# A change to a kernel

A Trainium2 kernel in Tile. Each change is traced through the code before it is run; then its result is given, and at the end why.

## The inputs

From the reference program:

~~~python
D_MODEL = 1024
BATCH = 1
SEQ = 1024
DEPTH = 1
HEAD_DIM = 64
N_HEADS = 4
BRANCH_W = N_HEADS * HEAD_DIM
N_BRANCH = 4
Q_BLOCK = 128
CMP_BLOCK = 32
SEL_BLOCK = 64
SEL_TOPK = 16
NSA_WINDOW = 512
SWA_WINDOW = 128
SWA_KV_HEADS = 2
RET_CHUNK = 128
RMS_EPS = 1e-6
LN_EPS = 1e-5
NEG_INF = -1e30
TINY = 1e-30
FORCED_SCORE = 1e4
IN_WIDTHS = (
    BRANCH_W, 6 * HEAD_DIM, 3 * N_HEADS, BRANCH_W,
    BRANCH_W, SWA_KV_HEADS * HEAD_DIM, SWA_KV_HEADS * HEAD_DIM, BRANCH_W,
    BRANCH_W, BRANCH_W, BRANCH_W, BRANCH_W,
    BRANCH_W, BRANCH_W, BRANCH_W, BRANCH_W,
)
IN_W = sum(IN_WIDTHS)
IN_OFFSETS = tuple(int(v) for v in np.cumsum(IN_WIDTHS)[:-1])
kernel_name = "hybrid_nsa_swa_stickbreak_retention"
_drawn_inputs = setup_inputs
def setup_inputs(seed: int = 0) -> dict:
    key = jax.random.key(seed)
    ks = jax.random.split(key, 14)
    D = D_MODEL
    f32 = jnp.float32
    def nrm(k, shape, fan):
        return jax.random.normal(k, shape, f32) * fan ** -0.5
    return {
        "x": jax.random.normal(ks[0], (BATCH, SEQ, D), f32),
        "c": jax.random.normal(ks[1], (BATCH, D), f32),
        "w_ada": nrm(ks[2], (DEPTH, D, 3 * D), D) * 0.5,
        "b_ada": 0.02 * jax.random.normal(ks[3], (DEPTH, 3 * D), f32),
        "norm_g": 1.0 + 0.05 * jax.random.normal(ks[4], (DEPTH, D), f32),
        "w_in": nrm(ks[5], (DEPTH, D, IN_W), D),
        "cmp_pos": 0.1 * jax.random.normal(ks[6], (DEPTH, 2, CMP_BLOCK, HEAD_DIM), f32),
        "cmp_w1": nrm(ks[7], (DEPTH, 2, CMP_BLOCK * HEAD_DIM, HEAD_DIM), CMP_BLOCK * HEAD_DIM),
        "cmp_w2": nrm(ks[8], (DEPTH, 2, HEAD_DIM, HEAD_DIM), HEAD_DIM),
        "sink": 0.5 * jax.random.normal(ks[9], (DEPTH, N_HEADS), f32),
        "w_merge": nrm(ks[10], (DEPTH, N_BRANCH, D, D), D),
        "w_br": nrm(ks[11], (DEPTH, N_BRANCH, BRANCH_W, D), BRANCH_W),
        "w_out": nrm(ks[12], (DEPTH, D, D), D),
        "final_g": 1.0 + 0.05 * jax.random.normal(ks[13], (D,), f32),
    }
def setup_inputs(seed=0):
    import zlib
    import numpy as np
    out = dict(_drawn_inputs(seed))
    spreads = {}
    factors = {'b_ada': 3.994, 'norm_g': 4.118, 'cmp_pos': 8.0, 'sink': 8.0}
    for name, (base, spread) in spreads.items():
        noise = np.random.default_rng([zlib.crc32(name.encode()), seed]).standard_normal(out[name].shape)
        drawn = base * np.exp(spread * noise) if base else spread * noise
        out[name] = jnp.asarray(drawn.astype(out[name].dtype))
    for name, factor in factors.items():
        out[name] = (out[name] * factor).astype(out[name].dtype)
    return out
~~~

## The kernel

This version passes the check below. Parts that the changes do not touch are left out, as marked.

~~~python
from contextlib import ExitStack
import numpy as np
import concourse.bass as bass
import concourse.tile as tile
from concourse import mybir
from concourse._compat import with_exitstack
F32 = mybir.dt.float32
F32R = mybir.dt.float32r
AF = mybir.ActivationFunctionType
ALU = mybir.AluOpType
PSUM = bass.MemoryType.PSUM
P = 128
S = 1024
D = 1024
NT = S // P
KC = D // P
# ... lines 17 to 27 left out
NV = 268
KB_ID, KB_DB, KB_ROW, KB_NS, KB_QS, KB_IS, KB_N = 0, 128, 384, 385, 393, 395, 399
KD_DM, KD_XI, KD_ZE, KD_N = 0, 512, 768, 772
KW_N = 672
def shape_constants():
# ... lines 33 to 51 left out
    for h in range(NH):
# ... lines 53 to 55 left out
        p, e = divmod(h, 2)
# ... lines 57 to 61 left out
    kw = np.zeros((P, KW_N), f)
    c = np.arange(640)
    d = i[:, None] + 512 - c[None, :]
    kw[:, :640] = np.where((d >= 0) & (d < 512), -d, NEG)
    c = np.arange(32)
    d = i[:, None] - 32 * (c[None, :] - 28) - 31
    kw[:, 640:] = np.where(d >= 0, -d, NEG)
    return kb, km, kd, ks, kw, g_chunk
G_CHUNK = shape_constants()[5]
def chunks(w):
    if w <= 512:
        return [(0, w)]
# ... lines 74 to 242 stand in the diff
    small = pool(ctx, "small", 4)
    wp = pool(ctx, "wp", 2)
    hp = ctx.enter_context(tc.tile_pool(name="hp", bufs=1))
    kbt = cst.tile([P, KB_N], F32, name="kbt")
    ident = kbt[:, KB_ID:KB_ID + P]
    identr = cst.tile([P, P], F32R, name="identr")
    maskr = cst.tile([P, P], F32R, name="maskr")
    mod = cst.tile([P, 24], F32, name="mod")
    silc = cst.tile([P, KC], F32, name="silc")
# ... lines 252 to 263 left out
    class Piece:
        def __init__(self, dma, split):
            self.dma, self.split, self.t = dma, split, None
    class Loads:
        def __init__(self):
            self.q, self.nd, self.ns = [], 0, 0
# ... lines 270 to 272 left out
                pc.t = wp.tile([P, 1024], F32, name=f"wst{self.nd}", tag="wst")
                pc.dma(pc.t)
                self.nd += 1
        def split_upto(self, n):
            while self.ns < n:
                self.dma_upto(self.ns + 1)
                pc = self.q[self.ns]
                pc.split(pc.t)
                self.ns += 1
                self.dma_upto(self.ns + 2)
    st = Loads()
# ... lines 284 to 289 left out
    class Item:
        def __init__(self, cost):
            self.cost, self.gen, self.after = cost, None, None
        def add(self, dma, split):
            st.q.append(Piece(dma, split))
            self.last = len(st.q)
    def add_item(cost):
        it = Item(cost)
        it.idx = len(items)
        items.append(it)
        return it
    def mtile_weights(it, srcs):
        def dma(t):
            o = 0
            v = t[:, :KC * P].rearrange("p (k c) -> p k c", c=P)
            for ap, n in srcs:
                sy.dma_start(v[:, :, o:o + n], ap)
                o += n
        def split(t):
            it.hi = wp.tile([P, KC, P], F32R, name=f"whi{it.idx}", tag="whi")
            it.lo = wp.tile([P, KC, P], F32R, name=f"wlo{it.idx}", tag="wlo")
            split_to(it.hi.rearrange("p k c -> p (k c)"), it.lo.rearrange("p k c -> p (k c)"), t[:, :KC * P], KC * P)
        it.add(dma, split)
    def win(o, n=P):
        return (w_in_v[:, :, o:o + n], n)
# ... lines 315 to 322 stand in the diff
            for d in it.gen():
                n += 1
                if n == it.mid and nxt is not None and nxt.gen is not None:
                    st.split_upto(nxt.last)
                yield d
            emitted.add(it)
    def mm3(ps, hi, lo, n0, first=True, last=True):
        sl = slice(n0, n0 + 512)
        for k in range(KC):
            yield [ps, hi, lo] if k == 0 else []
            te.matmul(ps, lhsT=hi[:, k, :], rhs=hh[:, k, sl], start=(k == 0), stop=False)
            te.matmul(ps, lhsT=hi[:, k, :], rhs=hl[:, k, sl], start=False, stop=False)
            te.matmul(ps, lhsT=lo[:, k, :], rhs=hh[:, k, sl], start=False, stop=(k == KC - 1))
    fstack = ctx.enter_context(ExitStack())
    fp = fstack.enter_context(tc.tile_pool(name="fp", bufs=1, side="right"))
    FA = fp.tile([P, 8, S], F32, name="FA")
    ac = ctx.enter_context(ExitStack())
    sp_pool = pool(ac, "sp", 4)
    pools = {"sp": sp_pool}
    def mitem(srcs, evac, done=None):
        it = add_item(10400.0)
        mtile_weights(it, srcs)
        it.mid = 8
# ... lines 346 to 349 left out
        def gen():
# ... lines 351 to 354 left out
        it.gen, it.halves = gen, halves
# ... lines 356 to 366 left out
    def ck_item(col, kk0, kk1, klo):
        def evac(ps, n):
            sl = slice(n * 512, n * 512 + 512)
            se.activation(kk0()[0:64, sl], ps[0:64], AF.Copy)
            se.activation(kk1()[64:128, sl], ps[64:128], AF.Copy)
            sy.dma_start(kk0()[64:128, sl].bitcast(F32), kk0()[0:64, sl].bitcast(F32))
            sy.dma_start(kk1()[0:64, sl].bitcast(F32), kk1()[64:128, sl].bitcast(F32))
            ve.tensor_tensor(klo()[0:64, sl], ps[0:64], kk0()[0:64, sl].bitcast(F32), ALU.subtract)
            ve.tensor_tensor(klo()[64:128, sl], ps[64:128], kk1()[64:128, sl].bitcast(F32), ALU.subtract)
        return mitem([win(col)], evac)
    def k2_item(srcs, kk0, ll0, kk1, ll1):
        def evac(ps, n):
            sl = slice(n * 512, n * 512 + 512)
            for a, b, kk, ll in ((0, 64, kk0(), ll0()), (64, 0, kk1(), ll1())):
                r, o = slice(a, a + 64), slice(b, b + 64)
                se.activation(kk[r, sl], ps[r], AF.Copy)
                ve.tensor_tensor(ll[r, sl], ps[r], kk[r, sl].bitcast(F32), ALU.subtract)
                sy.dma_start(kk[o, sl].bitcast(F32), kk[r, sl].bitcast(F32))
                sy.dma_start(ll[o, sl].bitcast(F32), ll[r, sl].bitcast(F32))
        return mitem(srcs, evac)
    def v_item(col, vout, tmp, is_d):
        def evac(ps, n):
            se.activation(tmp[:, n * 512:n * 512 + 512], ps, AF.Copy)
# ... lines 390 to 396 stand in the diff
                src = ps.rearrange("p (t c) -> p t c", c=P)
                if is_d:
                    se.activation(vout()[:, 4 * g:4 * g + 4, :], src, AF.Copy)
                else:
                    for e in range(2):
                        v = vout()[:, e, 4 * g:4 * g + 4, :]
                        se.activation(v[:, :, 0:64], src[:, :, 64 * e:64 * e + 64], AF.Copy)
                        ve.tensor_tensor(v[:, :, 64:128], src[:, :, 64 * e:64 * e + 64], v[:, :, 0:64].bitcast(F32), ALU.subtract)
        return mitem([win(col)], evac, done)
    def f_item(col, dst, scale):
        def evac(ps, n):
            se.activation(dst[:, n * 512:n * 512 + 512], ps, AF.Copy, scale=scale)
        return mitem([win(col)], evac)
    def z_item(col, y):
        def evac(ps, n):
            t = pools["t1"].tile([P, 512], F32, name=f"z{col}_{n}", tag="t1")
            sl = slice(n * 512, n * 512 + 512)
            se.activation(t, ps, AF.Tanh, scale=0.5)
            ve.scalar_tensor_tensor(t, t, 1.0, ps, op0=ALU.add, op1=ALU.mult)
            po.tensor_tensor(y[:, sl], y[:, sl], t, ALU.mult)
        return mitem([win(col)], evac)
    R = {}
    def rs(i):
# ... lines 420 to 458 left out
    def vab_gen():
        w = R["w"]
        whi = w[:, 0:8 * NV].rearrange("p (k c) -> p k c", c=NV)
        wlo = w[:, 8 * NV:16 * NV].rearrange("p (k c) -> p k c", c=NV)
# ... lines 463 to 478 left out
        ve.tensor_scalar(g, g, 1.0, None, op0=ALU.add)
        ve.reciprocal(g, g)
    it_v.gen = vab_gen
    it_aq = [None, None]
    it_aq[0] = q_item(A_Q, rs(AQ[0][0]), rs(AQ[0][1]), qs[0])
    W1S = (4, 5, 7, 4)
    def w1_load(i):
        t = Fs[W1S[i]].rearrange("p (r o) -> p r o", o=P)
        if i < 3:
            po.memset(t[0:64, :, 64:128], 0.0)
            po.memset(t[64:128, :, 0:64], 0.0)
        for j in range(2):
            b = slice(64 * j, 64 * j + 64)
            sy.dma_start(t[b, :, b], cmp_w1[0, j].rearrange("(r d) o -> d r o", d=HD)[:, 8 * i:8 * i + 8, :])
        return t
    def cmp_evac(ps, n):
        if n == 0:
            R["w1"] = [w1_load(i) for i in range(3)]
        ve.tensor_tensor(Fs[6][:, n * 512:n * 512 + 512].rearrange("p (c r) -> p c r", r=32),
                         ps.rearrange("p (c r) -> p c r", r=32),
                         post[:, None, :].to_broadcast([P, 16, 32]), ALU.add)
    def cmp_done():
# ... lines 501 to 516 stand in the diff
        ve.reciprocal(sg, sg)
        ve.tensor_tensor(sg, sg, o, ALU.mult)
        pk = pools["s"].tile([P, 512], F32, name="ckc", tag="s")
        pv = pools["s"].tile([P, 512], F32, name="cvc", tag="s")
        yield [pk, pv, sg]
        te.matmul(pk[0:64, 0:32], lhsT=w2t[0:64], rhs=sg[0:64], start=True, stop=True)
        te.matmul(pv[0:32, 0:64], lhsT=sg[64:128], rhs=w2t[64:128], start=True, stop=True)
        se.activation(kkc[0:64], pk[0:64, 0:32], AF.Copy)
        se.activation(kkc[64:128], pk[0:64, 0:32], AF.Copy)
        ve.tensor_tensor(llc[0:64], pk[0:64, 0:32], kkc[0:64].bitcast(F32), ALU.subtract)
        ve.tensor_tensor(llc[64:128], pk[0:64, 0:32], kkc[0:64].bitcast(F32), ALU.subtract)
        se.activation(vcr[:, 0:64], pv[0:32, 0:64], AF.Copy)
        ve.tensor_tensor(vcr[:, 64:128], pv[0:32, 0:64], vcr[:, 0:64].bitcast(F32), ALU.subtract)
        sy.dma_start(Fs[7][:, :KW_N], kw)
        sy.dma_start(Fs[6], ks)
    it_cmp = mitem([win(A_KC, 128)], cmp_evac, cmp_done)
    it_ak = k2_item([win(A_KS, 64), win(A_KW, 64)], rs(AK[0]), rs(AK[1]), rs(AK[2]), rs(AK[3]))
    it_aq[1] = q_item(A_Q + P, rs(AQ[1][0]), rs(AQ[1][1]), qs[1])
    it_zcd = [z_item(C_Z, Y["C", 0]), z_item(D_Z, Y["D", 0]), z_item(C_Z + P, Y["C", 1]), z_item(D_Z + P, Y["D", 1])]
    it_bq0 = q_item(B_Q, rs(BQ[0][0]), rs(BQ[0][1]), qs[0])
# ... lines 537 to 550 left out
    order = (it_first + it_c[0] + it_d[0] + it_c[1] + it_d[1] + [it_v, it_aq[0], it_ak, it_cmp, it_aq[1]] + it_zcd
# ... lines 552 to 554 left out
    it_v.after = "C1"
    it_cmp.after = "D1"
    it_bq0.after = "A0"
    it_bk.after = "A1"
# ... lines 559 to 561 left out
    M = {}
    wo_v = w_out[0].rearrange("(k p) c -> p k c", p=P)
    def wo_piece(it, half, j):
# ... lines 565 to 567 left out
        def split(t):
            hi, lo = M["wo"][half]
# ... lines 570 to 585 left out
    for i, br in enumerate("CDAB"):
        bi = "ABCD".index(br)
        wm_v = w_merge[0, bi].rearrange("(k p) c -> p k c", p=P)
        wb_v = w_br[0, bi].rearrange("(k p) c -> p k c", p=P)
        for m in range(8):
# ... lines 591 to 593 left out
            def gen(it=it, i=i, br=br, m=m):
# ... lines 595 to 597 left out
                last = i == 3 and m == 7
                ts = {}
                def out_part(n):
# ... lines 601 to 606 left out
                    t, acc = ts[n], M["acc"][:, m, sl]
# ... lines 608 to 634 left out
    n_mix = len(order)
    order = order + it_m + [it_w]
    for n, it in enumerate(order):
        it.idx = n
    pcs = st.q
    st.q = []
# ... lines 641 to 643 left out
    for it in items:
# ... lines 645 to 648 left out
    for it in items:
        st.q.extend(own[id(it)])
        it.last = len(st.q)
    xts = {}
    def load_x(t):
        xts[t] = sp_pool.tile([P, S], F32, name=f"xt{t}", tag="sp")
# ... lines 655 to 680 left out
    def finish_h(n):
        sl = slice(n * 512, n * 512 + 512)
        for k in range(KC):
            xn = FA[:, k, sl]
            if k % 2 == 0:
                ve.tensor_scalar(xn, xn, mod[:, 16 + k:17 + k], mod[:, k:k + 1], op0=ALU.mult, op1=ALU.add)
                ve.tensor_copy(hh[:, k, sl], xn)
                po.tensor_tensor(hl[:, k, sl], xn, hh[:, k, sl].bitcast(F32), ALU.subtract)
            else:
                se.activation(xn, xn, AF.Identity, scale=mod[:, 16 + k:17 + k], bias=mod[:, k:k + 1])
                se.activation(hh[:, k, sl], xn, AF.Copy)
                ve.tensor_tensor(hl[:, k, sl], xn, hh[:, k, sl].bitcast(F32), ALU.subtract)
    with ExitStack() as pc:
# ... lines 694 to 721 left out
        ve.tensor_scalar(e, e, 1.0, None, op0=ALU.add)
# ... lines 723 to 727 left out
        pm = ps_x.tile([P, 512], F32, name="pm", tag="pm", bufs=1)
        for t in range(4):
            for _ in norm_x(t, ps_x, "xp", lambda g: macc[2 + g]):
                pass
        for j in (0, 2, 1, 3):
            for k in range(KC):
                wt = px.tile([P, 512], F32, name=f"wad{j}_{k}", tag="wad")
                sy.dma_start(wt, w_ada[0, k * P:(k + 1) * P, j * 512:j * 512 + 512])
                if k == 0:
                    ve.tensor_scalar(macc[j], wt, silc[:, 0:1], None, op0=ALU.mult)
                else:
                    ve.scalar_tensor_tensor(macc[j], wt, silc[:, k:k + 1], macc[j], op0=ALU.mult, op1=ALU.add)
            for i in range(4):
                te.matmul(pm[:, 4 * j + i:4 * j + i + 1], lhsT=macc[j][:, i * P:(i + 1) * P], rhs=one, start=True, stop=True)
            if j == 2 or j == 3:
                o = 4 * (j - 2)
                for z in (o, o + 8):
                    ve.tensor_tensor(mod[:, z:z + 4], pm[:, z:z + 4], cols[:, 16 + z:20 + z], ALU.add)
                ve.scalar_tensor_tensor(mod[:, 16 + o:20 + o], mod[:, 8 + o:12 + o], 1.0, cols[:, 8 + o:12 + o],
                                        op0=ALU.add, op1=ALU.mult)
# ... lines 748 to 755 stand in the diff
        pt_pool = pool(ac, "pt", 3)
        yt_pool = pool(ac, "yt", 2)
        pools["t1"] = t1_pool
        pools["d"] = pool(ac, "ps_d", 2, space=PSUM)
        pools["s"] = pool(ac, "ps_s", 3, space=PSUM)
        pools["t"] = pool(ac, "ps_t", 2, space=PSUM)
        pools["y"] = pool(ac, "ps_y", 1, space=PSUM)
        RA = rp.tile([P, 5, S], F32R, name="RA")
        RV = rp.tile([P, 4, S], F32R, name="RV")
        RQ = [rp.tile([P, S], F32R, name=f"RQ{i}") for i in range(1)]
        RW = rp.tile([P, 2, S], F32R, name="RW")
        R["q"] = {0: RW[:, 0, :], 1: RW[:, 1, :], 11: RQ[0]}
        for i in range(5):
            R["q"][2 + i] = RA[:, i, :]
        for i in range(4):
            R["q"][7 + i] = RV[:, i, :]
        R["w"] = RA.rearrange("p a b -> p (a b)")
# ... lines 773 to 784 stand in the diff
                for bi, (yc, col, n, nk, v) in enumerate(blocks):
                    f = state[0]
                    state[0] = False
# ... lines 788 to 822 stand in the diff
            tmp = yt_pool.tile([P, 256], F32, name=f"yt{uid()}", tag="yt")
            se.activation(tmp[r, :n], y[o, ycol:ycol + n], AF.Copy)
            ve.tensor_tensor(dst[r, c0:c0 + n], y[r, ycol:ycol + n], tmp[r, :n], ALU.add)
        def c_units(p):
            kk = [slot(CK[p][0]), slot(CK[p][1])]
            klo = slot(CK[p][2])
            qq = [slot(CQ[p][0]), slot(CQ[p][1])]
            vv = R["v2"](CV[p])
            units = []
            for e in range(2):
                for m in range(4):
                    def front(res, e=e, m=m):
                        res["a"] = []
                        hr = slice(64 * e, 64 * e + 64)
                        for r in range(2):
# ... lines 838 to 840 left out
                            a = sp_pool.tile([P, S], F32, name=f"ca{uid()}", tag="sp")
                            res["a"].append(a)
                            carry = None
                            for c0, n in reversed(chunks(w)):
# ... lines 845 to 850 left out
                                l = t1_pool.tile([P, 512], F32, name=f"cl{uid()}", tag="t1")
# ... lines 852 to 859 left out
                                if c0 > 0:
                                    cy = small.tile([P, 1], F32, name=f"cy{uid()}", tag="cy")
# ... lines 862 to 865 left out
                    def back(res, e=e, m=m):
                        a0, a1 = res["a"]
                        y = pools["y"].tile([P, 512], F32, name=f"cy{uid()}", tag="y")
                        groups = []
                        for j in range(0, 2 * m, 2):
                            groups.append([(0, [a0[:, b * P:(b + 1) * P], a1[:, b * P:(b + 1) * P]], P, vv[:, e, b, :])
                                           for b in (j, j + 1)])
                        b = 2 * m
                        groups.append([(0, [a0[:, b * P:(b + 1) * P], a1[:, b * P:(b + 1) * P]], P, vv[:, e, b, :]),
                                       (P, [a1[:, (b + 1) * P:(b + 2) * P]], P, vv[:, e, b + 1, :])])
                        yield from pv_blocks(y, groups, True, True)
                        y_out(y, (Y["C", p], 2 * m * P), e, 0, 256)
                    units.append((front, back))
            return units
        def d_units(p):
# ... lines 881 to 885 left out
            units = []
            for n in range(NT):
                bl = slice(n * P, (n + 1) * P)
                def front(res, n=n, bl=bl):
                    sp = [pools["s"].tile([P, 512], F32, name=f"ds{uid()}", tag="s") for _ in range(2)]
                    yield sp
                    for e in range(2):
                        b = slice(64 * e, 64 * e + 64)
                        te.matmul(sp[e][:, 0:P], lhsT=DK[b, bl], rhs=DQ[b, bl], start=True, stop=True)
                    t = pools["t"].tile([P, 512], F32, name=f"dt{uid()}", tag="t")
                    yield [t]
                    te.transpose(t[:, 0:P], DK[:, bl], ident)
                    w = t1_pool.tile([P, 512], F32, name=f"dw{uid()}", tag="t1")
                    for e in range(2):
                        ve.tensor_tensor(w[:, e * P:(e + 1) * P], sp[e][:, 0:P], dm[:, e * P:(e + 1) * P], ALU.mult)
                        se.activation(w[:, 256 + 64 * e:320 + 64 * e], t[:, 64 * e:64 * e + 64], AF.Copy, scale=ze[:, e:e + 1])
                    po.tensor_tensor(w[:, 384:512], DQ[:, bl], xi, ALU.mult)
                    res["w"] = w
                def back(res, n=n, bl=bl):
# ... lines 905 to 920 left out
                    s6 = small.tile([P, 2, 6], F32, name=f"s6{uid()}", tag="s6")
                    mv = small.tile([P, 2, 2], F32, name=f"mv{uid()}", tag="mv")
                    rsd = small.tile([P, 2], F32, name=f"rs{uid()}", tag="rs")
# ... lines 924 to 929 left out
                    yt = yt_pool.tile([P, 256], F32, name=f"dyt{uid()}", tag="yt")
# ... lines 931 to 939 left out
        def a_units(p):
# ... lines 941 to 947 left out
            for i in range(NT):
# ... lines 949 to 954 left out
                    den = small.tile([P, 4], F32, name=f"den{uid()}", tag="den")
# ... lines 956 to 964 left out
                def front1(res, i=i, bl=bl):
                    w = (i + 1) * P
                    mx = small.tile([P, 8], F32, name=f"mx{uid()}", tag="mx")
                    segs = []
                    for e in range(2):
                        sps = sp_pool.tile([P, S], F32, name=f"as{uid()}", tag="sp")
                        init = -3e38
                        for c0, n in chunks(w):
# ... lines 973 to 976 left out
                            acc = mx[:, e:e + 1] if lastc else mx[:, 4 + e:5 + e]
# ... lines 978 to 984 left out
                def back1(res, i=i, bl=bl):
                    y = pools["y"].tile([P, 512], F32, name=f"ay{uid()}", tag="y")
                    ytile[i] = y
                    blocks = [(0, [res["p"][e][:, b * P:(b + 1) * P] for e in range(2)], P, v4[:, 0, b, :]) for b in range(i + 1)]
                    yield from pv_blocks(y, [blocks[j:j + 2] for j in range(0, len(blocks), 2)], True, False)
                def front2(res, i=i, bl=bl):
# ... lines 991 to 994 left out
                    mx = small.tile([P, 8], F32, name=f"mx{uid()}", tag="mx")
                    segw, segc = [], []
                    for e in range(2):
                        q = qq[e][:, bl]
                        sps = sp_pool.tile([P, S], F32, name=f"aw{uid()}", tag="sp")
# ... lines 1000 to 1003 left out
                        acc = mx[:, e:e + 1] if n == w else mx[:, 4 + e:5 + e]
# ... lines 1005 to 1021 left out
                def back2(res, i=i, bl=bl):
# ... lines 1023 to 1025 left out
                    blocks = [(0, [res["w"][e][:, b * P:(b + 1) * P] for e in range(2)], P, v4[:, 1, i - nb + 1 + b, :]) for b in range(nb)]
                    groups = [blocks[j:j + 2] for j in range(0, nb, 2)]
# ... lines 1028 to 1034 left out
        def b_units(p):
# ... lines 1036 to 1040 left out
            units = []
            for i in range(NT):
# ... lines 1043 to 1046 left out
                def front(res, i=i, bl=bl, w=w, k0=k0):
                    mx = small.tile([P, 8], F32, name=f"mx{uid()}", tag="mx")
                    den = small.tile([P, 4], F32, name=f"den{uid()}", tag="den")
                    sps = sp_pool.tile([P, S], F32, name=f"bs{uid()}", tag="sp").rearrange("p (e c) -> p e c", e=2)
                    ps = pools["s"].tile([P, 512], F32, name=f"bp{uid()}", tag="s")
                    po.tensor_copy(sps[:, :, w], sinks[:, 2 * p:2 * p + 2])
                    yield [ps]
                    for e in range(2):
                        o = ps[:, e * 256:e * 256 + w]
                        te.matmul(o, lhsT=qq[e][:, bl], rhs=kk[:, k0:k0 + w], start=True, stop=False)
                        te.matmul(o, lhsT=qq[e][:, bl], rhs=ll[:, k0:k0 + w], start=False, stop=True)
                    for e in range(2):
                        o = ps[:, e * 256:e * 256 + w]
                        ve.tensor_tensor_reduce(sps[:, e, :w], o, db[:, 256 - w:256], 1.0, sinks[:, 2 * p + e:2 * p + e + 1],
                                                ALU.add, ALU.max, mx[:, e:e + 1])
                    ve.tensor_tensor(mx[:, 0:2], mx[:, 0:2], ns, ALU.mult)
                    for e in range(2):
                        se.activation(sps[:, e, :w + 1], sps[:, e, :w + 1], AF.Exp, scale=SLOPES[2 * p + e], bias=mx[:, e:e + 1],
                                      accum_out=den[:, e:e + 1])
                    ve.tensor_scalar(den[:, 0:2], den[:, 0:2], TINY, None, op0=ALU.max)
                    ve.reciprocal(den[:, 0:2], den[:, 0:2])
                    for e in range(2):
                        po.tensor_scalar(sps[:, e, :w], sps[:, e, :w], den[:, e:e + 1], 1.0, op0=ALU.mult, op1=ALU.mult)
                    res["s"] = sps
                def back(res, i=i, nb=nb):
                    y = pools["y"].tile([P, 512], F32, name=f"by{uid()}", tag="y")
                    blocks = [(0, [res["s"][:, e, b * P:(b + 1) * P] for e in range(2)], P, v[:, i - nb + 1 + b, :]) for b in range(nb)]
                    yield from pv_blocks(y, [blocks], True, True)
                    for e in range(2):
                        y_out(y, (Y["B", p], i * P), e, e * P, P)
                units.append((front, back))
            return units
        def h_units():
            def front(t):
                def f(res):
                    yield from norm_x(t, pools["s"], "s", lambda g: t1_pool.tile([P, 512], F32, name=f"xq{t}_{g}", tag="t1"))
                    if t == 7:
                        finish_h(1)
                        sy.dma_start(DKST[:, :KD_N], kd)
                return f
            return [(front(t), lambda res: iter(())) for t in range(4, 8)]
        def lns(units):
            se.preload_act_table_set("natural_log_exp_and_others")
            return units
        groups = [
            ("H", [], h_units, 4),
            ("C0", it_c[0], lambda: lns(c_units(0)), 8),
            ("D0", it_d[0], lambda: d_units(0), 8),
            ("C1", it_c[1], lambda: lns(c_units(1)), 8),
            ("D1", it_d[1], lambda: d_units(1), 8),
            ("A0", [it_v, it_aq[0], it_ak, it_cmp], lambda: a_units(0), 16),
            ("A1", [it_aq[1]], lambda: a_units(1), 16),
# ... lines 1099 to 1105 stand in the diff
    with ExitStack() as mc:
        mp = mc.enter_context(tc.tile_pool(name="mp", bufs=1))
        M["tp"] = mc.enter_context(tc.tile_pool(name="mtp", bufs=4))
        pwp = mc.enter_context(tc.tile_pool(name="pwp", bufs=2))
        pools["g"] = mc.enter_context(tc.tile_pool(name="ps_g", bufs=3, space=PSUM))
        pools["p"] = mc.enter_context(tc.tile_pool(name="ps_p", bufs=3, space=PSUM))
        yh = mp.tile([P, 2, S], F32R, name="yh")
        yl = mp.tile([P, 2, S], F32R, name="yl")
        M["yh"], M["yl"], M["pw"] = yh, yl, {}
        def ysplit(br):
            for k in range(2):
                src = Y[br, k]
                for n in range(2):
                    sl = slice(n * 512, n * 512 + 512)
                    se.activation(yh[:, k, sl], src[:, sl], AF.Copy, scale=0.25)
                    ve.scalar_tensor_tensor(yl[:, k, sl], src[:, sl], 0.25, yh[:, k, sl].bitcast(F32),
                                            op0=ALU.mult, op1=ALU.subtract)
        M["ysplit"] = ysplit
        pst = {}
        def pw_dma(j):
            if j < 32:
                i, m = divmod(j, 8)
                bi = "ABCD".index("CDAB"[i])
# ... lines 1129 to 1131 left out
        def pwprep(j):
            if j < 32:
                t = pst.pop(j)
                hi = pwp.tile([P, 2, P], F32R, name=f"phi{j}", tag="phi")
                lo = pwp.tile([P, 2, P], F32R, name=f"plo{j}", tag="plo")
# ... lines 1137 to 1144 left out
        for _ in run_items(it_m[:24]):
# ... lines 1146 to 1156 left out
        for _ in g:
# ... lines 1158 to 1173 left out
    M["wo"].append([op.tile([P, KC, 512], F32R, name=f"wo1{v}") for v in "hl"])
    res = op.tile([P, NT, 512], F32, name="res")
    fgb = M["gacc"]
    ssq = op.tile([P, 8 * NT], F32, name="ssq")
    for ch in range(2):
        whi, wlo = M["wo"][ch]
# ... lines 1180 to 1210 left out
def kernel(**inputs):
# ... lines 1212 to 1217 left out
    arrays, args = {}, []
    consts = dict(zip(("kb", "km", "kd", "ks", "kw"), shape_constants()))
    for name in _INS + list(consts):
        a = _np.ascontiguousarray(consts[name] if name in consts else inputs[name])
        arrays[f"in_{name}_dram"] = a
        args.append(nc.dram_tensor(f"in_{name}_dram", a.shape, _mybir.dt.from_np(a.dtype), kind="ExternalInput").ap())
    for i, (shape, dtype) in enumerate(_OUTS):
        dt = _mybir.dt.from_np(_np.dtype(dtype))
        args.append(nc.dram_tensor(f"out_{i}_dram", shape, dt, kind="ExternalOutput").ap())
# ... lines 1227 to 1231 left out
~~~

## The check

Each version is built for the chip and then run in the instruction-level simulator with its race detector on. The run must end, and the outputs must be finite and agree with the reference within bounds. A version can fail by a data race, a semaphore race, a deadlock, NaN or inf, wrong values, a read of memory that it has not written, or a refusal by the build. The simulator fills memory that was never written with NaN and refuses most reads of bytes that still belong to an earlier tile. Tile gives a tile its slot at its first write; tiles of one tag take their slots in the order in which the code first writes them, while other ready work may be reordered; a deadlock over slots is found when the kernel is built.

## Change 1, to the kernel above

~~~diff
--- before.py
+++ after.py
@@ -74,169 +74,246 @@
     if w == 640:
         return [(0, 320), (320, 320)]
     return [(0, 512), (512, w - 512)]
-class Model:
-    LAT = 150.0
-    NAMES = ("xp", "d", "s", "t", "y", "sp", "t1", "hi", "lo", "whi", "wlo", "yt", "mx", "den", "s6", "mv", "rs", "cy", "sg")
+class Op:
+    __slots__ = ("eng", "calls", "dur", "lat", "preds", "succs", "new", "tiles", "prio", "start", "step", "acc")
+    def __init__(self, eng, prio, step):
+        self.eng, self.prio, self.step = eng, prio, step
+        self.calls, self.dur, self.lat = [], 0.0, 0.0
+        self.preds, self.succs, self.new, self.tiles, self.acc = set(), [], [], [], []
+class Program:
+    LAT = 180.0
     def __init__(self):
-        self.pe = 0.0
-        self.busy = {}
-        self.w = {}
-        self.r = {}
-        self.hist = {}
-    def key(self, ap):
-        return ap.tensor.name if isinstance(ap, bass.AP) else None
-    def ready(self, ap):
-        k = ap.tensor.name
-        return max(self.w.get(k, 0.0), self.r.get(k, 0.0)) + self.LAT
-    def slot(self, eng, at, dur):
-        b = self.busy.setdefault(eng, [])
-        while len(b) > 64:
-            b.pop(0)
-        t = at
-        for i, (s, e) in enumerate(b):
-            if t + dur <= s:
-                b.insert(i, (t, t + dur))
-                return t + dur
-            t = max(t, e)
-        b.append((t, t + dur))
-        return t + dur
-    def cost(self, eng, name, out, ins):
+        self.on = False
+        self.ops, self.hist, self.tile_of, self.tags = [], {}, {}, {}
+        self.step, self.rank = 0, 0
+        self.bulk = False
+    def new_tile(self, ap, tag, bufs):
+        t = {"tag": tag, "left": 0, "end": 0.0, "idx": None, "pre": not self.on}
+        self.tile_of[ap.tensor.name] = t
+        g = self.tags.setdefault(tag, {"bufs": bufs, "tiles": [], "next": 0, "ends": []})
+        g["tiles"].append(t)
+    @staticmethod
+    def box(ap):
+        stride, n = ap.ap[0]
+        if str(ap.space) == bass.MemoryType.PSUM:
+            return ap.tensor.name, 0, 128, 0, 1 << 30
+        p0, f0 = divmod(ap.offset, stride)
+        lo = hi = f0
+        for st, k in ap.ap[1:]:
+            if st > 0:
+                hi += st * (k - 1)
+            else:
+                lo += st * (k - 1)
+        return ap.tensor.name, p0, p0 + n, lo, hi + 1
+    def cost(self, eng, name, out, ins, kw):
         n = 1
         for d in out.shape[1:]:
             n *= d
         psum = any(str(a.space) == bass.MemoryType.PSUM for a in ins + [out])
+        if eng == "pe":
+            m = kw["rhs"] if "rhs" in kw else out
+            n = 1
+            for d in m.shape[1:]:
+                n *= d
+            if "rhs" in kw and m.dtype == F32:
+                return max(214.0, n * 1.668)
+            return max(107.0, n * 0.4167)
         if eng == "act":
-            return (52 if psum else 93) + 0.833 * max(n, ins[0].shape[-1])
+            return (52 if psum else 93) + 0.833 * max(n, ins[0].shape[-1] if ins else 0)
         if eng == "dve":
             fast = not psum and name in ("tensor_scalar", "tensor_copy")
             return 70 + n * (0.6 if fast else 1.04)
-        if name == "tensor_scalar":
-            return 70 + 1.2 * n
-        return 100 + 2.25 * n
-    def note(self, eng, name, args, kw):
+        if eng == "pool":
+            return 70 + 1.2 * n if name == "tensor_scalar" else 100 + 2.25 * n
+        return 60.0
+    def note(self, eng, name, fn, args, kw):
         aps = [a for a in list(args) + list(kw.values()) if isinstance(a, bass.AP)]
-        if not aps:
-            return
-        out, ins = aps[0], aps[1:]
-        outs = [out] + ([kw["accum_out"]] if "accum_out" in kw else [])
+        out, ins = (aps[0], aps[1:]) if aps else (None, [])
+        outs = [out] if aps else []
+        if "accum_out" in kw:
+            outs.append(kw["accum_out"])
         if name == "tensor_tensor_reduce":
-            outs.append(ins.pop())
-        if eng == "pe":
-            n = 1
-            for d in kw.get("rhs", out).shape[1:]:
-                n *= d
-            dur = max(107.0, n * 0.4167)
-            if "rhs" in kw and kw["rhs"].dtype == F32:
-                dur = max(214.0, n * 1.668)
-            start = self.pe
-            end = self.pe = start + dur
+            outs.append(ins[-1])
+        last = self.ops[-1] if self.ops else None
+        if eng == "pe" and last is not None and last.eng == "pe" and last.step == self.step:
+            op = last
         else:
-            at = max([self.w.get(self.key(a), 0.0) for a in ins + outs] + [self.r.get(self.key(a), 0.0) for a in outs])
-            end = self.slot(eng, at + self.LAT, self.cost(eng, name, out, ins))
-        for a in ins:
-            k = self.key(a)
-            if k in self.w:
-                self.r[k] = max(self.r.get(k, 0.0), end)
-        for a in outs:
-            k = self.key(a)
-            if k in self.w:
-                self.w[k] = max(self.w[k], end)
-    def new(self, ap, tag, bufs):
-        h = self.hist.setdefault(tag, [])
-        h.append(ap.tensor.name)
-        self.w[h[-1]] = 0.0
-        if len(h) > bufs:
-            o = h[-1 - bufs]
-            self.w[h[-1]] = max(self.w[o], self.r.get(o, 0.0))
+            self.rank += 1
+            op = Op(eng, (self.bulk == (eng == "pe"), self.rank), self.step)
+            self.ops.append(op)
+        i = len(self.ops) - 1
+        op.calls.append((fn, args, kw))
+        if name == "dma_start":
+            op.dur, op.lat = 60.0, 2500.0
+        elif aps:
+            op.dur += self.cost(eng, name, out, ins, kw)
+        else:
+            op.dur += 1300.0
+        for w, ap in [(False, a) for a in ins] + [(True, a) for a in outs]:
+            if str(ap.space) == bass.MemoryType.DRAM:
+                continue
+            b = self.box(ap)
+            h = self.hist.setdefault(b[0], [])
+            keep = []
+            for j, jw, q0, q1, g0, g1 in h:
+                if (w or jw) and q0 < b[2] and b[1] < q1 and g0 < b[4] and b[3] < g1:
+                    if j != i:
+                        op.preds.add(j)
+                    if w and b[1] <= q0 and q1 <= b[2] and b[3] <= g0 and g1 <= b[4]:
+                        continue
+                keep.append((j, jw, q0, q1, g0, g1))
+            keep.append((i, w) + b[1:])
+            self.hist[b[0]] = keep
+            t = self.tile_of.get(b[0])
+            if t is not None and t not in op.tiles:
+                op.tiles.append(t)
+                t["left"] += 1
+                if t["idx"] is None:
+                    t["idx"] = i
+                    if not t["pre"]:
+                        op.new.append(t)
+    def run(self, gen):
+        for _ in gen or ():
+            self.step += 1
+        self.step += 1
+    def schedule(self):
+        import heapq
+        ops = self.ops
+        for i, op in enumerate(ops):
+            for j in op.preds:
+                ops[j].succs.append(i)
+        for g in self.tags.values():
+            live = [t for t in g["tiles"] if t["idx"] is not None]
+            pre = [t for t in live if t["pre"]]
+            g["free"] = g["bufs"] - len(pre)
+            g["q"] = [t for t in live if not t["pre"]]
+            g["ends"] = []
+        left = [len(op.preds) for op in ops]
+        ready = [0.0] * len(ops)
+        engs = ("pe", "act", "dve", "pool", "sp")
+        free = dict.fromkeys(engs, 0.0)
+        fut = {e: [] for e in engs}
+        now = {e: [] for e in engs}
+        parked = {}
+        def gate(i):
+            t = 0.0
+            for x in ops[i].new:
+                g = self.tags[x["tag"]]
+                if g["q"][0] is not x and not any(g["q"][k] is x and all(y in ops[i].new for y in g["q"][:k])
+                                                  for k in range(1, min(4, len(g["q"])))):
+                    parked.setdefault(x["tag"], []).append(i)
+                    return None
+                need = sum(1 for y in ops[i].new if y["tag"] == x["tag"])
+                if g["free"] < need:
+                    k = need - max(g["free"], 0)
+                    if len(g["ends"]) < k:
+                        parked.setdefault(x["tag"], []).append(i)
+                        return None
+                    t = max(t, sorted(g["ends"])[k - 1] + self.LAT)
+            return t
+        def offer(i):
+            t = gate(i)
+            if t is not None:
+                heapq.heappush(fut[ops[i].eng], (max(ready[i], t), ops[i].prio, i))
+        for i in range(len(ops)):
+            if left[i] == 0:
+                offer(i)
+        done = 0
+        order = []
+        while done < len(ops):
+            best = None
+            for e in engs:
+                while fut[e] and fut[e][0][0] <= free[e]:
+                    _, p, i = heapq.heappop(fut[e])
+                    heapq.heappush(now[e], (p, i))
+                if now[e]:
+                    t = free[e]
+                elif fut[e]:
+                    t = fut[e][0][0]
+                else:
+                    continue
+                if best is None or t < best[0]:
+                    best = (t, e)
+            assert best is not None, "no instruction can go on"
+            t, e = best
+            if not now[e]:
+                while fut[e] and fut[e][0][0] <= t:
+                    _, p, i = heapq.heappop(fut[e])
+                    heapq.heappush(now[e], (p, i))
+            _, i = heapq.heappop(now[e])
+            op = ops[i]
+            if op.new:
+                g = gate(i)
+                if g is None:
+                    continue
+                if g > t:
+                    heapq.heappush(fut[e], (g, op.prio, i))
+                    continue
+            op.start = t
+            end = t + op.dur
+            free[e] = end
+            order.append(i)
+            done += 1
+            touched = set()
+            for x in op.new:
+                g = self.tags[x["tag"]]
+                g["q"].remove(x)
+                if g["free"] > 0:
+                    g["free"] -= 1
+                else:
+                    g["ends"].remove(min(g["ends"]))
+                touched.add(x["tag"])
+            for x in op.tiles:
+                x["left"] -= 1
+                x["end"] = max(x["end"], end + op.lat)
+                if x["left"] == 0:
+                    self.tags[x["tag"]]["ends"].append(x["end"])
+                    touched.add(x["tag"])
+            for j in op.succs:
+                lat = op.lat if op.lat else (0.0 if ops[j].eng == e else self.LAT)
+                ready[j] = max(ready[j], end + lat)
+                left[j] -= 1
+                if left[j] == 0:
+                    offer(j)
+            for tag in touched:
+                for j in parked.pop(tag, []):
+                    offer(j)
+        order.sort(key=lambda i: (ops[i].start, i))
+        return order
+    def issue(self):
+        names = []
+        for i in self.schedule():
+            op = self.ops[i]
+            for fn, args, kw in op.calls:
+                r = fn(*args, **kw)
+                names.append((r, op, len(op.calls)))
+        self.trace = names
 class Engine:
-    def __init__(self, model, eng, which):
-        self._m, self._e, self._w = model, eng, which
+    def __init__(self, prog, eng, which):
+        self._p, self._e, self._w = prog, eng, which
     def __getattr__(self, name):
-        f, m, w = getattr(self._e, name), self._m, self._w
+        f, p, w = getattr(self._e, name), self._p, self._w
         def call(*a, **k):
-            r = f(*a, **k)
-            if name != "dma_start":
-                m.note(w, name, a, k)
-            return r
+            if not p.on:
+                return f(*a, **k)
+            p.note(w, name, f, a, k)
         return call
 class Pool:
-    def __init__(self, model, pool, bufs):
-        self._m, self._p, self._b = model, pool, bufs
+    def __init__(self, prog, pool, bufs):
+        self._m, self._p, self._b = prog, pool, bufs
     def tile(self, shape, dt, name, tag=None, bufs=None):
         kw = {} if bufs is None else {"bufs": bufs}
         ap = self._p.tile(shape, dt, name=name, **({} if tag is None else {"tag": tag}), **kw)
         if tag is not None:
-            self._m.new(ap, (id(self), tag), bufs or self._b)
+            self._m.new_tile(ap, (id(self), tag), bufs or self._b)
         return ap
-class Stream:
-    def __init__(self):
-        self.gen, self.deps = None, None
-    def start(self, gen):
-        self.gen = gen
-        return self.resume()
-    def resume(self):
-        try:
-            self.deps = next(self.gen)
-            return True
-        except StopIteration:
-            self.gen = None
-            return False
-def drive(model, groups, dense, after_items):
-    done = set()
-    flat = [(g, i) for g in range(len(groups)) for i in range(groups[g][3])]
-    units = {}
-    F, B, Dn = Stream(), Stream(), Stream()
-    fi = bi = 0
-    results = {}
-    Dn.start(dense)
-    def est(s):
-        return max([model.ready(a) for a in s.deps] + [0.0])
-    while True:
-        if B.gen is None and bi < fi and (bi < fi - 1 or F.gen is None):
-            g, i = flat[bi]
-            if not B.start(units[g][i][1](results[bi])):
-                bi += 1
-                if i == groups[g][3] - 1:
-                    done.add(groups[g][0])
-                continue
-        if F.gen is None and fi < len(flat) and fi - bi < 2:
-            g, i = flat[fi]
-            if all(n in after_items for n in groups[g][1]):
-                if g not in units:
-                    units[g] = groups[g][2]()
-                results[fi] = {}
-                F.start(units[g][i][0](results[fi]))
-                fi += 1
-                continue
-        cands = [(s, est(s)) for s in (B, F) if s.gen is not None]
-        if Dn.gen is not None and not (isinstance(Dn.deps, str) and Dn.deps not in done):
-            dn = 0.0 if isinstance(Dn.deps, str) else est(Dn)
-        else:
-            dn = None
-        pick = next((s for s, t in cands if t <= model.pe), None)
-        if pick is None:
-            t = min([t for _, t in cands], default=None)
-            if dn is not None and (t is None or dn <= max(model.pe, t)):
-                pick, t = Dn, dn
-            elif cands:
-                pick = next(s for s, u in cands if u == t)
-            else:
-                if Dn.gen is None and fi == len(flat) and bi == fi:
-                    return
-                assert dn is not None, "no stream can go on"
-            model.pe = max(model.pe, t)
-        if not pick.resume() and pick is B:
-            g, i = flat[bi]
-            bi += 1
-            if i == groups[g][3] - 1:
-                done.add(groups[g][0])
 @with_exitstack
 def hybrid_kernel(ctx: ExitStack, tc: tile.TileContext, x, c, w_ada, b_ada, norm_g, w_in, cmp_pos,
                   cmp_w1, cmp_w2, sink, w_merge, w_br, w_out, final_g, kb, km, kd, ks, kw, out):
     nc = tc.nc
-    md = Model()
-    te, ve, se, po = (Engine(md, e, n) for e, n in ((nc.tensor, "pe"), (nc.vector, "dve"), (nc.scalar, "act"), (nc.gpsimd, "pool")))
-    sy = nc.sync
+    md = Program()
+    te, ve, se, po, sy = (Engine(md, e, n) for e, n in ((nc.tensor, "pe"), (nc.vector, "dve"), (nc.scalar, "act"),
+                                                        (nc.gpsimd, "pool"), (nc.sync, "sp")))
     def pool(stack, name, bufs, **kw):
         return Pool(md, stack.enter_context(tc.tile_pool(name=name, bufs=bufs, **kw)), bufs)
     cst = ctx.enter_context(tc.tile_pool(name="cst", bufs=1))
@@ -315,8 +392,6 @@
     emitted = set()
     def run_items(its):
         for it in its:
-            if it.after is not None:
-                yield it.after
             st.split_upto(it.last)
             nxt = items[it.idx + 1] if it.idx + 1 < len(items) else None
             n = 0
@@ -390,7 +465,6 @@
         def done():
             for g in range(2):
                 ps = pools["d"].tile([P, 512], F32, name=f"vt{col}_{g}", tag="d")
-                md.w[ps.tensor.name] = max(md.w[ps.tensor.name], md.pe + 800.0 * (1 - g))
                 yield [ps]
                 for j in range(4):
                     te.transpose(ps[:, j * P:(j + 1) * P], tmp[:, (4 * g + j) * P:(4 * g + j + 1) * P], ident)
@@ -501,16 +575,12 @@
         zb = Fs[6].rearrange("p (c r) -> p c r", r=32)
         pj = pools["s"].tile([P, 512], F32, name="cj", tag="s")
         o = pj[:, 0:32]
-        md.w[pj.tensor.name] = md.pe + 1000.0
         for r in range(32):
             if r % 2 == 0:
                 yield [pj]
             te.matmul(o, lhsT=R["w1"][r // 8][:, r % 8, :], rhs=zb[:, :, r], start=(r == 0), stop=(r == 31))
             if r == 7:
                 R["w1"].append(w1_load(3))
-                md.w[pj.tensor.name] = max(md.w[pj.tensor.name], md.pe)
-            if r == 23:
-                md.w[pj.tensor.name] = md.pe + 1500.0
         sg = small.tile([P, 32], F32, name="sg", tag="sg", bufs=1)
         se.activation(sg, o, AF.Exp, scale=-1.0)
         ve.tensor_scalar(sg, sg, 1.0, None, op0=ALU.add)
@@ -748,8 +818,6 @@
         st.dma_upto(2)
         for t in range(4, 8):
             load_x(t)
-        st.split_upto(1)
-        finish_h(0)
     with ac:
         rp = ac.enter_context(tc.tile_pool(name="rp", bufs=1))
         t1_pool = pool(ac, "t1", 2)
@@ -773,12 +841,14 @@
         R["v4"] = RV.rearrange("p g (t c) -> p g t c", c=P)
         R["v2"] = lambda s: (RW if s == 0 else RA[:, 3:5, :]).rearrange("p g (t c) -> p g t c", c=P)
         slot = lambda i: R["q"][i]
+        md.on = True
+        st.split_upto(1)
+        finish_h(0)
         cnt = [0]
         def uid():
             cnt[0] += 1
             return cnt[0]
         def pv_blocks(y, groups, first, last):
-            pend = []
             state = [first]
             def flush(g):
                 blocks, hi, lo, fin = g
@@ -788,35 +858,23 @@
                     te.matmul(y[:, yc:yc + n], lhsT=v, rhs=hi[:nk, col:col + n], start=f, stop=False)
                     te.matmul(y[:, yc:yc + n], lhsT=v, rhs=lo[:nk, col:col + n], start=False,
                               stop=(fin and bi == len(blocks) - 1))
-            gi = 0
-            t = None
-            while gi < len(groups) or pend:
-                if t is None and gi < len(groups):
-                    t = pools["t"].tile([P, 512], F32, name=f"t{uid()}", tag="t")
-                    tdeps = [t] + [p for blk in groups[gi] for p in blk[1]]
-                pdeps = [y, pend[0][1], pend[0][2]] if pend else None
-                tr = None if t is None else max(md.ready(a) for a in tdeps)
-                pr = None if pdeps is None else max(md.ready(a) for a in pdeps)
-                if t is not None and len(pend) < 3 and (pr is None or tr <= max(pr, md.pe)):
-                    yield tdeps
-                    col = 0
-                    blocks = []
-                    for yc, srcs, nk, v in groups[gi]:
-                        c0 = col
-                        for p in srcs:
-                            te.transpose(t[:nk, col:col + P], p, ident)
-                            col += P
-                        blocks.append((yc, c0, col - c0, nk, v))
-                    hi = pt_pool.tile([P, 512], F32R, name=f"hi{uid()}", tag="hi")
-                    lo = pt_pool.tile([P, 512], F32R, name=f"lo{uid()}", tag="lo")
-                    se.activation(hi[:nk, :col], t[:nk, :col], AF.Copy)
-                    ve.tensor_tensor(lo[:nk, :col], t[:nk, :col], hi[:nk, :col].bitcast(F32), ALU.subtract)
-                    gi += 1
-                    t = None
-                    pend.append((blocks, hi, lo, last and gi == len(groups)))
-                else:
-                    yield pdeps
-                    flush(pend.pop(0))
+            for gi, group in enumerate(groups):
+                t = pools["t"].tile([P, 512], F32, name=f"t{uid()}", tag="t")
+                yield
+                col = 0
+                blocks = []
+                for yc, srcs, nk, v in group:
+                    c0 = col
+                    for p in srcs:
+                        te.transpose(t[:nk, col:col + P], p, ident)
+                        col += P
+                    blocks.append((yc, c0, col - c0, nk, v))
+                hi = pt_pool.tile([P, 512], F32R, name=f"hi{uid()}", tag="hi")
+                lo = pt_pool.tile([P, 512], F32R, name=f"lo{uid()}", tag="lo")
+                se.activation(hi[:nk, :col], t[:nk, :col], AF.Copy)
+                ve.tensor_tensor(lo[:nk, :col], t[:nk, :col], hi[:nk, :col].bitcast(F32), ALU.subtract)
+                yield
+                flush((blocks, hi, lo, last and gi == len(groups) - 1))
         def y_out(y, dst_cols, e, ycol, n):
             dst, c0 = dst_cols
             r, o = (slice(0, 64), slice(64, 128)) if e == 0 else (slice(64, 128), slice(0, 64))
@@ -1099,7 +1157,35 @@
             ("B0", [it_bq0, it_bk], lambda: b_units(0), 8),
             ("B1", [it_bq1], lambda: b_units(1), 8),
         ]
-        drive(md, groups, run_items(order[:n_mix]), emitted)
+        names = [g[0] for g in groups]
+        state = {"g": 0}
+        def group():
+            _, needs, make, _ = groups[state["g"]]
+            assert all(n in emitted for n in needs)
+            state["g"] += 1
+            md.bulk = False
+            for front, back in make():
+                res = {}
+                md.run(front(res))
+                md.run(back(res))
+            md.bulk = True
+        md.bulk = True
+        for it in order[:n_mix]:
+            if it.after is not None:
+                while names.index(it.after) >= state["g"]:
+                    group()
+            for d in run_items([it]):
+                if d == "H":
+                    group()
+                md.step += 1
+            md.step += 1
+            while 0 < state["g"] < len(groups) and all(n in emitted for n in groups[state["g"]][1]):
+                group()
+        while state["g"] < len(groups):
+            group()
+        md.on = False
+        with tc.manual_schedule():
+            md.issue()
     astack = ctx.enter_context(ExitStack())
     acc = astack.enter_context(tc.tile_pool(name="accp", bufs=1)).tile([P, 8, S], F32, name="acc")
     M["acc"] = acc
~~~

### Trace

1. Hunks in order.
- `Model`, `Stream` and `drive` go. `Op` and `Program` come: calls are recorded, ordered by a list scheduler, then issued.
- `Engine` defers calls while `p.on`. `Pool.tile` registers tiles per `(id(self), tag)`. `sy` is now wrapped too.
- `run_items` no longer yields `it.after`. The `md.w` hints leave `v_item` and `cmp_done`.
- `st.split_upto(1)` and `finish_h(0)` move behind the opening of rp, t1, pt, yt and the PSUM pools, after `md.on = True`.
- `pv_blocks` becomes a plain loop over tags t, hi, lo.
- The driver becomes a sequential recording, then `md.issue()` under `tc.manual_schedule()`.
- No tile shape, pool size or PSUM bank changes: d 2 + s 3 + t 2 + y 1 = 8 banks.

2. Are the recorded arguments still right when issued? `note` keeps `(fn, args, kw)`. The arguments are access patterns and constants, and lambdas such as `kk0()` are evaluated at recording. No printed line uses the return value of an engine call. Lines left out are not judged.

3. Are all dependencies recorded? `outs = [out]`, plus `accum_out`, plus `ins[-1]` for `tensor_tensor_reduce`. In `b_units` the last positional operand there is `mx[:, e:e + 1]`, so the accumulator is a write. Matmul and transpose put the output first. `memset` has an output and no input, and `cost` guards `ins[0]` with `if ins else 0`. DMAs skip the DRAM side, and each printed DMA in the recorded region reads an input tensor from DRAM or copies SBUF to SBUF.

4. Boxes. For `kk1()[64:128, 512:1024]` in RA (row 5·1024 = 5120, row index 1), the offset is 64·5120 + 1024 + 512, so `divmod` gives p0 = 64, f0 = 1536, and the box ends at 2048. The broadcast `post[:, None, :]` has step 0 and adds nothing. PSUM uses the whole tile, one bank.

5. Is an old entry dropped too early? A strided write such as `v[:, :, 0:64]` has a bounding box wider than what it writes, and `continue` drops entries inside it. The pred on j is added before the drop, and any later access that overlaps j's box overlaps the wider box of i, a write, so order follows through i. For `j == i` the pred is skipped, and the drop leaves an entry with the same index. Nothing is lost.

6. Merging on PE. Calls merge only if `last.eng == "pe"` and the step is equal, so they are adjacent in the recording. Could one merged op both free a slot and need it? In `pv_blocks` a `yield` stands between `flush` and the next transposes, and y (one buffer) is last read by `y_out` on ACT and DVE. In `cmp_done` pk and pv are both first written in one op, and `gate` admits the second since `q[:1]` is in `op.new`. s has 3 buffers and pj is last read before that point. In d front two s tiles need 2 ≤ 3.

7. Is the issue order topological? `op.start = t`, and `ready[j] >= end`. Every duration is positive (60, 1300 or a cost), so start_j > start_pred and `order.sort` by start keeps preds first. Tile then sees writes and reads in an order that respects each recorded RAW, WAR and WAW, and derives its own semaphores from it.

8. Slots. A slot enters `ends` only when `left == 0`, and a new first write needs `t >= ends[k-1] + LAT`. So in issue order every access of the old tile precedes the new first write, which rules out a wait cycle over slots. sp starts with xt4..xt7 as `pre`, hence free = 4 − 4 = 0, and each returns after its last recorded use. wst starts with the two tiles from `dma_upto(2)`: also 0 free, released by `split`.

9. Can the scheduler stop at `"no instruction can go on"`? Per tag the queue is in `tile()` order. The earliest unscheduled op in recorded order has all preds done; if its tile heads the queue, all holders precede it, and the sequential recording holds few enough. Creation order against first-write order: pv_blocks t, hi, lo, then y; cmp pj, pk, pv; B front mx, den, sps, ps in different tags; C front `a`, then its t1 tile; within each tag all agree. Parked ops are offered again when their tag is touched. The bodies of `mitem`'s generator and parts of `a_units` are left out.

10. Tiles used after `md.on = False`. The last wst tiles have only their DMA recorded, and whi/wlo of the first merge item only the split. Their slots count as free, but no later tile of those tags is recorded. Later real uses come after `issue`, and Tile sees them.

11. Group order. `it_v.after = "C1"`: `while names.index(it.after) >= state["g"]` runs groups up to C1. Eager groups run when their needs are emitted, with H excluded by `0 < state["g"]`. First trip: an item yields "H", `group()` records norm_x for t = 4..7 and `finish_h(1)`, then the second halves read hh. Middle: after `it_cmp`, A0 is recorded before `it_aq[1]`; `it_bq0.after` A0 is met. Last: B1, then the final `while`. A second "H" before C0's needs are emitted would stop at the `assert` in `group()`; its source is left out, so it is not assumed.

12. Does the moved `finish_h(0)` read closed memory? It uses FA, mod, hh, hl, none from pools of `pc`. `split_upto(1)` uses wp. Both are recorded before the first item reads hh. `Pool` objects stay bound to names, so `id(self)` is not reused for the printed ones.

13. `se.preload_act_table_set` has no operands and may float to any time. An activation table load is put before each activation that needs one, as the Trainium skill's ScalarE page on activation LUTs says, so this costs time only.

14. PSUM accumulation: each group lies in one bank-wide tile, and whole-tile boxes keep that tile's matmuls in recorded order. Interleaving with groups of other tiles then hits other banks, whose bits a `start` does not clear, as the skill's PSUM page states. In `pv_blocks`, `state[0]` gives start only to the first matmul, and `stop` falls on the last group's last block.

15. Weighing. No fault follows from the printed lines. The riskiest access is a first write into a reused slot in the new global order; `self.tags[x["tag"]]["ends"].append(x["end"])` under `left == 0` closes it. What remains is the unseen generator code (a repeated "H", odd tile order) and the builder's manual mode. The forecast is a pass.

Verdict before the run: it passes the check (chance of passing: 75 in 100).

### Result

The version deadlocked.

~~~text
DeadlockException: Deadlock detected!
Tile wst7_571 (needed by I-2493, InstDMACopy from kernel.py::288) is waiting for a slot of tag 'wst' of pool 'wp' (bufs=2); all of that tag's slots are held by wst5_411, wst6_566.
Tile dw163_595 (needed by I-2331, InstTensorTensor from kernel.py::288) is waiting for a slot of tag 't1' of pool 't1' (bufs=2); all of that tag's slots are held by cl88_502, dw152_584.
If the tiles on a line above must be live at the same time, raise bufs= for their tag or give some of them another tag.
  line 1313, in kernel: with _tile.TileContext(nc) as tc:
~~~

## Trying a fix

The message names `wst` held by wst5 and wst6, and `t1` held by cl88 and dw152 while dw163 waits. In `d_units`, `w` is written in disjoint column ranges by DVE, ACT and Pool. `note` puts only the first recorded write in `op.new`, and disjoint boxes give no predecessor. The Pool write `w[:, 384:512]`, needing only `DQ` and `xi`, can thus be issued ungated, ahead of earlier `t1` tiles. It blocks its queue; the `wst` splits likely wait behind. The change's recorder set this off. Every later access must follow the recorded first write; mending `note` also covers `sps[:, 0, :w]` in `b_units` and the small tiles. Likewise a `wst` tile loaded for the merge part looks free after its DMA, so `schedule` must keep it held.

~~~diff
--- before.py
+++ after.py
@@ -173,4 +173,6 @@
                     if not t["pre"]:
                         op.new.append(t)
+                elif t["idx"] != i:
+                    op.preds.add(t["idx"])
     def run(self, gen):
         for _ in gen or ():
@@ -267,5 +269,5 @@
                 x["left"] -= 1
                 x["end"] = max(x["end"], end + op.lat)
-                if x["left"] == 0:
+                if x["left"] == 0 and not (op.lat and x in op.new):
                     self.tags[x["tag"]]["ends"].append(x["end"])
                     touched.add(x["tag"])
~~~

With `t["idx"]` as a predecessor, no access of a tile starts before the gated write, so slots are claimed in queue order after all old accesses. The new edges point backwards in the recording and cannot form a cycle. Holding a tile whose only recorded access is its DMA affects the last `wst` loads, which nothing recorded follows. Left-out generators, tile creation order and numerical faults hidden by the deadlock remain the risks; a pass is likelier than not. Chance of passing: 77 in 100.

The patched version passed the check.

The run confirms the patched version as a whole (it was not run on a chip), but neither hunk alone. For the check it cures the fault with more order than needed: a disjoint write can no longer be issued before the recorded first one. "Every later access must follow" is too strong: gating whichever access is issued first would do. "must keep it held" is unproven, and that hunk misses a load of two DMAs, as the second is not in `op.new`.

## Why change 1 failed

The rule is in the stated check: Tile gives a tile its slot at its first write. Here `issue` makes the calls, so the order that it emits is the order of first writes. Before the change, each wrapped call was issued when the code made it, so the first write in the code was also the first one handed to Tile. Deferring the calls removed that, and `gate` tests only the recorded claimant. The link from a blocked Pool queue to the `wst` line of the message is inferred, since the body of `split_to` is not printed.

On a chip. The build stops while the instructions are being ordered, so no program exists and nothing reaches a chip.

The trace in hindsight. Step 8 went wrong: "every access of the old tile precedes the new first write". It took the op in `op.new` to be the first one issued. Step 4's own box arithmetic, applied to the column ranges in `d_units` front, gives the writes no mutual `preds`. Following `gate` for the `po` op, whose `new` is empty, returns 0.0 with no slot test.

Step 9 compared creation order with the recorded first-write order and left out the D front tile `dw`. Those two orders agree for `dw` as well; the order of first writes as issued is the one that had to be compared. Its claim that the scheduler itself does not stop was not what failed: scheduling ended and Tile found the deadlock. Step 10 was too quick as well. By `self.dma_upto(self.ns + 2)`, two `wst` tiles can be left with only their DMA recorded, and the first of them counts as free while the second still needs a slot. The second hunk closes this gap for loads of one DMA, but no run shows that it mattered.

Step 15 named the right risk, a first write into a reused slot, and closed it with `left == 0`, which governs release and not who claims. The patched version makes the recorded claimant the first access issued, which is what step 8 had assumed.

To carry over. When a hand-written scheduler reorders recorded calls, check that the slot test applies to whichever access of a tile is issued first, not only to the one recorded first. Tiles with several independent writers to disjoint ranges are the case to try.
